# A change to a kernel

A Trainium2 kernel in raw Bass. Each change is traced through the code before it is run; then its result is given, and at the end why.

## The inputs

From the reference program:

~~~python
D_MODEL = 1024
BATCH = 1
SEQ = 1024
DEPTH = 2
GRID_W = 64
CTX_LEN = 256
D_MIX = 1024
HEAD_DIM = 64
EPS = 1e-6
A_GROUPS = 4
A_WIDTH = A_GROUPS * HEAD_DIM
CHUNK = 128
B_HEADS = 8
B_KV_HEADS = 2
B_GROUP = B_HEADS // B_KV_HEADS
B_WIDTH = B_HEADS * HEAD_DIM
B_KV_WIDTH = B_KV_HEADS * HEAD_DIM
Q_BLOCK = 128
ATTN_SCALE = HEAD_DIM ** -0.5
ROPE_THETA = 10000.0
HALF_ROT = HEAD_DIM // 2
ROPE_FREQS = HALF_ROT // 2
C_HEADS = 4
C_WIDTH = C_HEADS * HEAD_DIM
M_CHUNK = 128
F_BIAS_LO = 3.0
F_BIAS_HI = 6.0
SPLIT_SIZES = (A_WIDTH, A_WIDTH, A_WIDTH,
               B_WIDTH, B_KV_WIDTH, B_KV_WIDTH, B_WIDTH,
               C_WIDTH, C_WIDTH, C_WIDTH, C_WIDTH, C_WIDTH, 4 * C_HEADS)
D_IN = 3 * A_WIDTH + 2 * B_WIDTH + 2 * B_KV_WIDTH + 5 * C_WIDTH + 4 * C_HEADS
DEPTH_2 = 1
GLA_HEADS = 4
GLA_DK = 128
GLA_DV = 256
GLA_RANK = 16
GLA_TAU = 16.0
GLA_CHUNK = 64
GLA_QK = GLA_HEADS * GLA_DK
GLA_V = GLA_HEADS * GLA_DV
RET_HEADS = 4
RET_DK = 128
RET_DV = 256
def setup_inputs(seed=0):
    out = dict(first_inputs(seed))
    for name, value in second_inputs(seed + 1).items():
        if name != "x":
            out[name + "_2"] = value
    return out
def setup_inputs(seed=0):
    import zlib
    import numpy as np
    out = dict(_drawn_inputs(seed))
    spreads = {}
    factors = {'b_s': 8.0,
     'g_q': 8.0,
     'g_k': 8.0,
     'g_head': 5.52,
     'b_router_group_2': 3.547,
     'b_router_expert_2': 3.763}
    for name, (base, spread) in spreads.items():
        noise = np.random.default_rng([zlib.crc32(name.encode()), seed]).standard_normal(out[name].shape)
        drawn = base * np.exp(spread * noise) if base else spread * noise
        out[name] = __import__('jax').numpy.asarray(drawn.astype(out[name].dtype))
    for name, factor in factors.items():
        out[name] = (out[name] * factor).astype(out[name].dtype)
    return out
~~~

## The kernel

This version passes the check below. Parts that the changes do not touch are left out, as marked.

~~~python
from contextlib import ExitStack
import numpy as np
import concourse.bass as bass
from concourse import mybir
F32 = mybir.dt.float32
I32 = mybir.dt.int32
U32 = mybir.dt.uint32
ALU = mybir.AluOpType
ACT = mybir.ActivationFunctionType
AX = mybir.AxisListType.X
NC_T = 2
NL_T = 8
# ... lines 13 to 24 left out
        self.sem, self.step, self.n, self.at, self.counted = sem, step, 0, {}, False
    def by(self, *key):
        self.n += self.step
        assert self.at.setdefault(key, self.n) == self.n, key
        return self.sem, self.step
    def of(self, *key):
        return self.sem, (self.at[key] if self.counted else self.at.get(key, 1))
# ... lines 32 to 53 left out
def mid(ap, n):
    p, m = ap.shape
    return ap.unsqueeze(1).broadcast_to([p, n, m])
# ... lines 57 to 59 left out
        ins = e.matmul(out, l, r, start=(i == 0), stop=(i == n - 1))
    return ins
def turn(e, pairs, idn):
    for o, i in pairs:
        ins = e.transpose(o, i, idn)
    return ins
def tile(t):
    return slice(t * 128, (t + 1) * 128)
def half(g):
    return slice(g * 512, (g + 1) * 512)
# ... lines 70 to 87 left out
    before = None
# ... lines 89 to 92 left out
        before = u
    next(before, None)
    next(before, None)
def program(nc, I, out):
    with ExitStack() as ctx:
# ... lines 98 to 106 left out
        def signal(name, step=1):
# ... lines 108 to 116 left out
        P = [psum[:, i, :] for i in range(8)]
# ... lines 118 to 133 left out
        al = Arena(arena)
        ident, ones, sel4, bsel, small = al(128), al(128), al(4, 128), al(128), al(64)
# ... lines 136 to 166 left out
        proj, turned, prod = signal("pe_projected"), signal("pe_turned"), signal("pe_multiplied")
        acop, aexp, arst = signal("a_copied"), signal("a_exponentials"), signal("a_rstd")
        vsta, vcop, vmul = signal("v_statistics"), signal("v_copied"), signal("v_products")
        gmul = signal("g_products")
        const_in, stage_in = landed("constants_landed"), landed("stage_constants_landed")
# ... lines 172 to 187 left out
        def sp_setup(e):
            for dst, src in ((ident, I["k_ident"]),
# ... lines 190 to 193 left out
                e.dma_start(dst, src).then_inc(*const_in.by(const_in.n))
# ... lines 195 to 241 left out
        def v_ada_mod(e, n, g, bank):
            dst = (MODs[0], MODs[1], MOD2)[n]
# ... lines 244 to 246 left out
        al.at = top
# ... lines 248 to 333 left out
        al.at = keep
# ... lines 335 to 349 left out
        def pe_gm(e, l):
# ... lines 351 to 354 left out
            for p in range(NT // 2 + 1):
# ... lines 356 to 368 left out
                if p:
                    for t in gm_pair(l, p - 1):
                        x_ = vu[:, t % 4, :]
# ... lines 372 to 378 left out
        def a_gm(e, l):
            for p in range(NT // 2 + 1):
# ... lines 381 to 400 left out
                if p < NT // 2:
                    for t in (2 * p, 2 * p + 1):
                        e.wait_ge(*proj.of("gm1", l, t))
                        e.activation(KV[:, t, :], P[t % 2][:, 256:512], ACT.Copy).then_inc(*acop.by("kv", l, t))
                        if t in tiles_of(l):
# ... lines 406 to 411 left out
                            e.activation(vu[:, t % 4, :], P[2 + t % 2], ACT.Copy).then_inc(*acop.by("gmx", l, t))
        def v_gm_tile(e, l, t):
            x_ = vu[:, t % 4, :]
# ... lines 415 to 424 left out
            e.tensor_tensor(t1, t1, x_, ALU.mult).then_inc(*vmul.by("gmarg", l, t))
# ... lines 426 to 474 left out
        al.at = keep
# ... lines 476 to 487 left out
        def qk_parts(t, kind):
            n = 2 if kind == "k" else 8
            x_ = KV[:, t, 0:128] if kind == "k" else qs[:, t % 4, :]
            y_, z_, st = t1b[:, t % 2, 0:64 * n], t2b[:, t % 2, 0:64 * n], stb[:, t % 2, 0:n]
# ... lines 492 to 522 left out
        def a_qk(e, l):
            def norm(t, kind):
                n, x_, y_, z_, st = qk_parts(t, kind)
# ... lines 526 to 528 left out
            for p in range(NT // 2 + 1):
                ts, before = (2 * p, 2 * p + 1), (2 * p - 2, 2 * p - 1)
                if p < NT // 2:
                    for t in ts:
                        if t in tiles_of(l):
# ... lines 534 to 536 left out
                            e.activation(qs[:, t % 4, :], P[t % 2], ACT.Copy).then_inc(*acop.by("q", l, t))
                if p:
                    for t in before:
                        e.wait_ge(*turned.of("k", l, t))
                        e.activation(kT[:, :, tile(t)], P[2 + t % 2][:, 0:256].rearrange("p (g t) -> p g t", g=2),
                                     ACT.Copy).then_inc(*acop.by("kT", l, t))
# ... lines 543 to 559 left out
        def g_qk(e, l):
            def part(t, kind):
                n, x_, y_, z_, st = qk_parts(t, kind)
# ... lines 563 to 566 left out
                e.tensor_tensor(y_, x_, x_, ALU.mult).then_inc(*gmul.by("sq", l, t, kind))
# ... lines 568 to 584 left out
        def v_qk(e, l):
            e.wait_ge(*stage_in.of("qk", l))
            def part(t, kind):
                n, x_, y_, z_, st = qk_parts(t, kind)
# ... lines 589 to 664 left out
        al.at = mark
# ... lines 666 to 697 left out
        def pe_att(e, l):
# ... lines 699 to 703 left out
            def turn_P(u, g):
                take(g % 2)
                n = att_tiles(l, u) * 128
                turn(e, [(P[5 + g % 2][:, tile(2 * j + r)], Pm[:, u % 2, r * n + (2 * g + j) * 128:r * n + (2 * g + j + 1) * 128])
                         for j in range(2) for r in range(2)], ident).then_inc(*turned.by("P", l, u, g))
                bank_free[g % 2] = copied_P(l, u, g)
            def turn_values(u):
                e.wait_ge(*acop.of("values", l, u))
                take(1)
                turn(e, [(P[6][:, 0:128], Of[:, u % 2, :])], ident).then_inc(*turned.by("values", l, u))
                bank_free[1] = vmul.of("att", l, u)
            for u in range(len(units) + 2):
                if u < len(units):
# ... lines 717 to 720 left out
                    for r, a_, b_ in score_parts(l, u):
# ... lines 722 to 725 left out
                        if (r, b_) in ((0, T), (0, n - 256), (1, 256)) or n < T:
                            ins.then_inc(*prod.by("scores", l, u, r, b_))
# ... lines 728 to 760 left out
        def v_att(e, l):
            units = att_units(l)
            for u in range(len(units) + 2):
# ... lines 764 to 778 left out
                if 0 < u <= len(units):
                    for g in range(3, att_tiles(l, u - 1) // 2):
                        e.wait_ge(*turned.of("P", l, u - 1, g))
                        e.tensor_copy(PT[:, half(g)], P[5 + g % 2]).then_inc(*vcop.by("PT", l, u - 1, g))
# ... lines 783 to 797 left out
        def a_att(e, l):
            units = att_units(l)
            for u in range(len(units) + 1):
                if u:
                    for g in range(min(3, att_tiles(l, u - 1) // 2)):
                        e.wait_ge(*turned.of("P", l, u - 1, g))
                        e.activation(PT[:, half(g)], P[5 + g % 2], ACT.Copy).then_inc(*acop.by("PT", l, u - 1, g))
# ... lines 805 to 807 left out
                        e.wait_ge(*turned.of("P", l, u - 2, att_tiles(l, u - 2) // 2 - 1))
# ... lines 809 to 812 left out
                if u:
# ... lines 814 to 817 left out
                    e.activation(Of[:, v % 2, :], P[7][:, 0:128], ACT.Copy).then_inc(*acop.by("values", l, v))
        al.at = keep
# ... lines 820 to 825 left out
        al.at = top
# ... lines 827 to 868 left out
        def pe_ml_keys(e, l, t):
# ... lines 870 to 875 left out
            turn(e, [(P[4 + i][:, tile(j)], kc[:, t, tile(j)]) for j in range(2)], ident).then_inc(*turned.by("mlk", l, t))
        def a_ml(e, l):
            for t in range(NT + 1):
                if t < NT:
# ... lines 880 to 887 left out
                    e.activation(graw[:, i, :], P[2 + i][:, 0:256], ACT.Copy).then_inc(*acop.by("mlg", l, t))
# ... lines 889 to 893 left out
            for t in range(NT):
                e.wait_ge(*proj.of("ml4", l, t))
                e.activation(kc[:, t, :], P[t % 2][:, 0:256], ACT.Copy, scale=0.125).then_inc(*acop.by("mlk", l, t))
# ... lines 897 to 1099 left out
        def v_step(e, l, d, n):
            c, cs, full, full1 = step_of(l, d, n)
            p0, p1, pO = P[4 * d:4 * d + 3]
            pr, s_ = (p0, p1), scst[:, d, :]
# ... lines 1104 to 1136 left out
            if full:
# ... lines 1138 to 1143 left out
                if second(d, n) is None:
                    e.tensor_tensor(H3, n3[:, :, 0:64], bc(s_[:, 0:4], 64), ALU.mult).then_inc(*vmul.by("h", l, d, n))
# ... lines 1146 to 1152 left out
            if full and second(d, n) is not None:
                e.wait_ge(*gmul.of("sq", l, d, n))
                vo.seq(e, e.tensor_reduce(s_[:, 4:8], sqb[:, d, :].rearrange("p (h n) -> p h n", h=4), AX, ALU.add))
                e.tensor_scalar(s_[:, 4:8], s_[:, 4:8], 1.0 / 64, 1e-6, ALU.mult, ALU.add).then_inc(*vsta.by("hn", l, d, n))
        def a_step(e, l, d, n):
# ... lines 1158 to 1167 left out
            if full and second(d, n) is not None:
                s_ = scst[:, d, 4:8]
                e.wait_ge(*vsta.of("hn", l, d, n))
                ao.seq(e, e.activation(s_, s_, ACT.Ln))
                e.activation(s_, s_, ACT.Exp, scale=-0.5).then_inc(*arst.by("hn", l, d, n))
        def g_step(e, l, d, n):
# ... lines 1174 to 1181 left out
            if full and second(d, n) is not None:
                e.wait_ge(*vmul.of("h", l, d, n))
                if n and second(d, n - 1) is not None and full1:
                    e.wait_ge(*vsta.of("hn", l, d, n - 1))
                e.tensor_tensor(sqb[:, d, :], HF[:, c, :], HF[:, c, :], ALU.mult).then_inc(*gmul.by("sq", l, d, n))
            yield
            if full and second(d, n) is not None:
                H3 = HF[:, c, :].rearrange("p (h n) -> p h n", h=4)
                e.wait_ge(*arst.of("hn", l, d, n))
# ... lines 1191 to 1202 left out
        al.at = top
        yT = al(8, T)
        al.at = keep
# ... lines 1206 to 1259 left out
        def v_gate_diag(e, l, n):
            for q in range(2):
# ... lines 1262 to 1264 left out
                e.tensor_tensor(dg[:, q], mid(ident, 4), bc(cols, 128), ALU.mult).then_inc(*vsta.by("gate_row", l, n, q))
        def a_gate_rows(e, l, n):
            for q in range(2):
                e.wait_ge(*prod.of("gate_row", l, n, q))
                e.activation(gtr[:, gates_of(l)[n], half(q)], grow_bank(n, q), ACT.Copy).then_inc(*acop.by("gate_row", l, n, q))
# ... lines 1270 to 1282 left out
        def a_row(e, key, dst, n, banks):
            for j in range(n):
                e.wait_ge(*prod.of(*key, j))
                e.activation(dst[:, tile(j)], banks[j % len(banks)][:, 0:128], ACT.Copy).then_inc(*acop.by(*key, j))
# ... lines 1287 to 1341 left out
        def a_out(e, l):
# ... lines 1343 to 1348 left out
            def stats(key, t, src, s_):
# ... lines 1350 to 1352 left out
                e.activation(sqo, src, ACT.Square, accum_out=s_).then_inc(*arst.by(key + "s", l, t))
            def root(key, t, s_):
                e.wait_ge(*vsta.of(key, l, t))
                ao.seq(e, e.activation(s_, s_, ACT.Ln))
                e.activation(s_, s_, ACT.Exp, scale=-0.5).then_inc(*arst.by(key, l, t))
# ... lines 1358 to 1391 left out
        def v_out(e, l):
# ... lines 1393 to 1397 left out
            def mean(key, t, s_):
                e.wait_ge(*arst.of(key + "s", l, t))
                e.tensor_scalar(s_, s_, 1.0 / 1024, 1e-6, ALU.mult, ALU.add).then_inc(*vsta.by(key, l, t))
# ... lines 1401 to 1406 left out
            else:
                for u in range(NC_T):
                    s_ = sso[:, 1, u:u + 1]
                    mean("nin", u, s_)
                    e.wait_ge(*arst.of("nin", l, u))
                    e.tensor_scalar(Y[:, u, :], Y[:, u, :], s_, None, ALU.mult).then_inc(*vmul.by("norm", l + 1, u))
# ... lines 1413 to 1447 left out
        al.at = top
        xnT_2 = al(8, T)
        mask_at = al.at - 1024
        lmask, AF = al(8, 128), al(8)
        work = al.at
        OT, Yc = al(8, 1024), al(8, 1024)
# ... lines 1454 to 1457 left out
        al.at = work
        BF, BB, VT, KT, QT = [0, 0], [0, 0], [0, 0], [0, 0], [0, 0]
# ... lines 1460 to 1463 left out
        E, KF, KDF, KDB, WLR = al(T), al(2, 128), al(2, 128), al(2, 128), al(2, 128)
# ... lines 1465 to 1484 left out
        def due(g, slots, after=0):
            return [(h, i) for h in range(4) for i, s in enumerate(slots) if SLOTS * h + s + after == g]
        def due_next(g, slots, after=0):
# ... lines 1488 to 1501 left out
        def sp_gla_const(e):
# ... lines 1503 to 1508 left out
            e.dma_start(lmask, I["k_lmask"]).then_inc(*stage_in.by("lmask"))
            for t in tiles_of(1):
                e.wait_ge(*stored[t % 2].of(1, t))
        def sp_gla(e):
# ... lines 1513 to 1527 left out
            e.dma_start(OT[:, 0:6, :], OTD).then_inc(*ot_in.by("gla"))
# ... lines 1529 to 1539 left out
        def pe_lr_turn(e, t):
# ... lines 1541 to 1543 left out
            turn(e, [(P[3][0:32, 128:256], lrs[:, t % 2, :])], ident).then_inc(*turned.by("lr", t))
        def a_lr(e, t):
# ... lines 1546 to 1548 left out
            e.activation(lrs[:, t % 2, :], P[3][:, 0:32], ACT.Copy).then_inc(*acop.by("lr", t))
        def a_lr_turned(e, t):
            e.wait_ge(*turned.of("lr", t))
            e.activation(LRT[0:32, tile(t)], P[3][0:32, 128:256], ACT.Copy).then_inc(*acop.by("lrT", t))
        def pe_gla_z(e, h, i):
            d, n = divmod(i, 3)
            a_, b_ = COLS3[n]
# ... lines 1556 to 1561 left out
            e.matmul(P[6][:, 0:b_ - a_], WLR[0:32, d, :], LRT[0:32, a_:b_], start=True, stop=True).then_inc(*proj.by("z", h, i))
# ... lines 1563 to 1581 left out
        def v_gla_decay(e, h, i):
            d, n = divmod(i, 3)
            b_ = (BF, BB)[d][h % 2]
# ... lines 1585 to 1589 left out
            for c in range(5 * n - 5, 5 * n):
                v_, e_ = b_[:, tile(c)], E[:, tile(c)]
                if d:
                    v_, e_ = v_[:, ::-1], e_[:, ::-1]
# ... lines 1594 to 1600 left out
        def a_gla_end(e, h, i):
            b_, order = BB[h % 2], back_order()
# ... lines 1603 to 1636 left out
        def pe_gla_turn(e, h, f):
            t, b = back_order()[f], tile_bank(f)
            e.wait_ge(*acop.of("gla", h, f))
            turn(e, [(b[:, tile(1)], tmb[:, f % 2, 128:256])] +
                 ([(b[:, tile(0)], tmb[:, f % 2, 0:128])] if t >= NC_T else []), ident).then_inc(*turned.by("gla", h, f))
# ... lines 1642 to 1656 left out
        def pe_gla_kdb(e, h, n):
# ... lines 1658 to 1661 left out
            turn(e, [(P[5][:, 0:128], E[:, tile(c)])], ident).then_inc(*turned.by("kdb", h, n))
        def a_gla_kdb(e, h, n):
            e.wait_ge(*turned.of("kdb", h, n))
            e.activation(KDB[:, n % 2, :], P[5][:, 0:128], ACT.Copy).then_inc(*acop.by("kdb", h, n))
# ... lines 1666 to 1669 left out
        def v_gla_back(e, h, n):
            c, dst = back_order()[n], back_state(h, n + 1)
            e.wait_ge(*prod.of("back", h, n))
            if n == 0:
                e.tensor_copy(dst, P[5][:, 256:512]).then_inc(*vsta.by("back", h, n))
# ... lines 1675 to 1678 left out
        def a_gla_forth_end(e, h, c):
            b_ = BF[h % 2]
# ... lines 1681 to 1691 left out
        def pe_gla_kdf(e, h, c):
# ... lines 1693 to 1699 left out
            turn(e, [(P[4][:, 0:128], KF[:, c % 2, :])], ident).then_inc(*turned.by("kdf", h, c))
        def a_gla_kdf(e, h, c):
            e.wait_ge(*turned.of("kdf", h, c))
            e.activation(KDF[:, c % 2, :], P[4][:, 0:128], ACT.Copy).then_inc(*acop.by("kdf", h, c))
# ... lines 1704 to 1706 left out
        def v_gla_forth(e, h, c):
            dst = Sf[:, (c + 1) % 2, :]
            e.wait_ge(*prod.of("forth", h, c))
            if c == 0:
                e.tensor_copy(dst, P[4][:, 256:512]).then_inc(*vsta.by("forth", h, c))
# ... lines 1712 to 1780 left out
        def v_gla_scores(e, h, s):
            hf, n = s // 8, s % 8 - 1
            ac3 = gla_half(h, hf)[4]
            if n < 0:
                e.wait_ge(*prod.of("diagonal", h, hf))
                if not (h or hf):
                    e.wait_ge(*stage_in.of("lmask"))
# ... lines 1788 to 1818 left out
        def a_gla_gate(e, h, c):
            if c % 2 == 0:
# ... lines 1821 to 1823 left out
                e.activation(gz, P[6].rearrange("p (a b) -> p a b", a=2), ACT.Copy).then_inc(*acop.by("gg", h, (c - NC_T) // 2))
# ... lines 1825 to 1880 left out
        def pe_gla_out_turn(e, h, c):
# ... lines 1882 to 1885 left out
            turn(e, [(P[4][:, tile(j)], tm[:, c % 2, tile(j)]) for j in range(2)], ident).then_inc(*turned.by("gla_o", h, c))
        def a_gla_out(e, h, c):
            ts, i = tile(c - NC_T), c % 2
            e.wait_ge(*turned.of("gla_o", h, c))
            if h < 3:
                dst = ost[:, i, :].rearrange("p (j t) -> p j t", j=2)
                if h or c >= NC_T + 2:
                    e.wait_ge(*(ot_out[i].of(h, c - 2) if c >= NC_T + 2 else ot_out[i].of(h - 1, NT - 2 + i)))
            else:
                dst = OT[:, 6:8, ts]
                for j in range(2):
                    e.wait_ge(*ot_out[j].of(2, NT - 2 + j))
            e.activation(dst, P[4][:, 0:256].rearrange("p (j t) -> p j t", j=2), ACT.Copy).then_inc(*acop.by("gla_o", h, c))
# ... lines 1899 to 1996 left out
        al.at = ret_work
# ... lines 1998 to 2049 left out
        al.at = ret_work
# ... lines 2051 to 2131 left out
        def v_ret_in(e, h):
            order = back_order()
            vo.seq(e, e.memset(Sfr[:, 0, :], 0.0))
            for p in range(NT + 1):
# ... lines 2136 to 2139 left out
                if NC_T <= p < NT:
# ... lines 2141 to 2143 left out
                    e.tensor_tensor(ty.rearrange("p (a d) -> p a d", a=2), tmr[:, i, :].rearrange("p (a d) -> p a d", a=2),
                                    mid(rope2[:, i, 0:128], 2), ALU.mult).then_inc(*vsta.by("ret_rope", h, p))
# ... lines 2146 to 2222 left out
        def pe_ret_turn(e, h, c):
# ... lines 2224 to 2227 left out
            turn(e, [(P[6 + i][:, tile(j)], tmr[:, i, tile(j)]) for j in range(2)], ident).then_inc(*turned.by("ret_o", h, c))
# ... lines 2229 to 2257 left out
        def v_ret_out(e, h):
            e.wait_ge(*stage_in.of("ret", h))
            v_ret_scores(e, h, NC_T)
            for c in range(NC_T, NT):
                i = c % 2
                g_, o_, s1, s2 = ggr[:, i, :], tmr[:, i, :], rst2[:, 4 * i:4 * i + 1], rst2[:, 4 * i + 1:4 * i + 2]
# ... lines 2264 to 2266 left out
                v_logsig(e, g_, P[5][:, 0:256], g_).then_inc(*vsta.by("ret_gate", h, c))
                e.wait_ge(*aexp.of("ret_gates", h, c))
                e.tensor_tensor(g_, P[5][:, 0:256], g_, ALU.mult).then_inc(*vmul.by("ret_gate", h, c))
# ... lines 2270 to 2279 left out
                e.scalar_tensor_tensor(o_, o_, s2, g_, ALU.mult, ALU.mult).then_inc(*vmul.by("ret_o", h, c))
        def a_ret_turn(e, h, c):
            e.wait_ge(*turned.of("ret_o", h, c))
            e.activation(OT[:, 2 * h:2 * h + 2, tile(c - NC_T)], P[6 + c % 2][:, 0:256].rearrange("p (j t) -> p j t", j=2),
                         ACT.Copy).then_inc(*acop.by("ret_oT", h, c))
        def a_ret_out(e, h):
            for c in range(NC_T, NT):
# ... lines 2287 to 2296 left out
                e.activation(o_, P[2 + i][:, 0:256], ACT.Copy, accum_out=s1).then_inc(*acop.by("ret_o", h, c))
# ... lines 2298 to 2334 left out
        al.at = ret_work
        gtr2, xr2, sq2, ss2 = al(1024), al(2, 1024), al(1024), al(NL_T)
        dgs["gate_row2"] = al(2, 128)
        XO = xnT_2.rearrange("p k t -> p (k t)")[:, 0:8192].rearrange("p (t n) -> p t n", t=8)
        gtr3 = xnT_2.rearrange("p k t -> p (k t)")[:, 8192:9216]
        def sp_out2(e):
            load_w(e, ("out2", 0), I["w_out2"][0], 512, proj.of("merge_m", "br", 0, 7))
            load_w(e, ("out2", 1), I["w_out2"][1], 512, proj.of("merge_b", "br", 1, 7))
            all_met(e, ("merged", "br"))
            for t in range(NL_T):
                if t >= 2:
                    e.wait_ge(*vmul.of("out2x", t - 2, 1))
                e.dma_start(xr2[:, t % 2, :], X2[tile(t), :]).then_inc(*rows_in[t % 2].by("res2", t))
            e.wait_ge(*acop.of("gate_row2", 7))
            sp_route(e)
# ... lines 2350 to 2355 stand in the diff
            e.wait_ge(*acop.of("gate_row2", 7))
            for t in range(NL_T):
                for h in range(2):
                    if t >= 4:
                        e.wait_ge(*(vcop if h else acop).of("y2", t - 4))
                    turn(e, [(P[2 * (t % 4) + h][:, tile(j)], Yc[:, t, tile(4 * h + j)]) for j in range(4)], ident
# ... lines 2362 to 2368 stand in the diff
                            e.wait_ge(*vmul.of("out2g", t - 2, g))
                        else:
# ... lines 2371 to 2383 stand in the diff
            for t in range(NL_T):
                e.wait_ge(*turned.of("y2", t, 0))
                for j in range(4):
                    ins = e.activation(OT[:, j, tile(t)], P[2 * (t % 4)][:, tile(j)], ACT.Copy)
                ins.then_inc(*acop.by("y2", t))
            for t in range(NL_T + 1):
                if t:
# ... lines 2391 to 2397 stand in the diff
                    s_ = ss2[:, t:t + 1]
                    e.wait_ge(*vmul.of("out2x", t, 1))
                    if t:
                        e.wait_ge(*arst.of("out2s", t - 1))
                    e.activation(sq2, XO[:, t, :], ACT.Square, accum_out=s_).then_inc(*arst.by("out2s", t))
                    e.wait_ge(*vsta.of("out2", t))
                    ao.seq(e, e.activation(s_, s_, ACT.Ln))
                    e.activation(s_, s_, ACT.Exp, scale=-0.5).then_inc(*arst.by("out2", t))
        def v_out2(e):
            v_row(e, ("gate_row2",), MOD2[:, 16:24, 0], 8)
# ... lines 2408 to 2412 left out
            e.wait_ge(*acop.of("gate_row2", 7))
            for t in range(NL_T + 1):
                if t < NL_T:
                    for g in range(2):
                        e.wait_ge(*proj.of("out2", t, g))
                        e.tensor_tensor(XO[:, t, half(g)], P[2 * (t % 2) + g], gtr2[:, half(g)], ALU.mult
                                        ).then_inc(*vmul.by("out2g", t, g))
                        e.wait_ge(*rows_in[t % 2].of("res2", t))
                        e.wait_ge(*vmul.of("out2g", t, g))
                        e.tensor_tensor(XO[:, t, half(g)], XO[:, t, half(g)], xr2[:, t % 2, half(g)], ALU.add
                                        ).then_inc(*vmul.by("out2x", t, g))
                if t:
# ... lines 2425 to 2431 stand in the diff
                    s_ = ss2[:, t:t + 1]
                    e.wait_ge(*arst.of("out2s", t))
                    e.tensor_scalar(s_, s_, 1.0 / 1024, 1e-6, ALU.mult, ALU.add).then_inc(*vsta.by("out2", t))
# ... lines 2435 to 2448 stand in the diff
        sl = sel4.rearrange("p a b -> p (a b)")
        s8, ints = sl[:, 0:96].rearrange("p (a b) -> p a b", a=12), sl[:, 96:264].bitcast(I32)
        sidx, gidx, widx, base = ints[:, 0:32], ints[:, 32:64], ints[:, 64:96], ints[:, 96:168]
        w12, eps = s8[:, 9:11, :], sl[:, 272:273]
# ... lines 2453 to 2455 left out
        def sp_route(e):
            e.dma_start(br, I["b_router"].partition_broadcast(128)).then_inc(*stage_in.by("b_router"))
            e.dma_start(rev, I["k_rev"]).then_inc(*stage_in.by("k_rev"))
            e.dma_start(tri, I["k_tri"]).then_inc(*stage_in.by("k_tri"))
            e.dma_start(iota, I["k_iota"]).then_inc(*stage_in.by("k_iota"))
# ... lines 2461 to 2476 stand in the diff
            e.matmul(b[:, 0:256], ones, PS[:, 0:8, :].rearrange("p t x -> p (t x)"), start=False, stop=True)
            ins = e.matmul(b[:, 256:288], ones, PS[:, 8, :], start=True, stop=True)
            ins.then_inc(*prod.by("ranks"))
            e.wait_ge(*vsta.of("gate_row3"))
            for j in range(8):
                ins = e.matmul(P[6 + j // 4][:, tile(j % 4)], ones, dg3[:, j, :], start=True, stop=True)
            ins.then_inc(*prod.by("gate_row3"))
            e.wait_ge(*vmul.of("slots"))
            for n in range(16):
# ... lines 2486 to 2494 stand in the diff
            e.activation(s8[:, 8, :], s8[:, 8, :], ACT.Exp).then_inc(*aexp.by("second"))
            e.wait_ge(*prod.of("gate_row3"))
# ... lines 2497 to 2503 stand in the diff
                    for a in range(m):
                        ins = e.memset(dst[:, i, :].rearrange("p (a b) -> p a b", b=m)[:, :, a], float(at[i][a]))
            ins.then_inc(*gmul.by("places"))
# ... lines 2507 to 2509 left out
            go.seq(e, e.tensor_tensor(dl, dl, rb, ALU.subtract))
            e.wait_ge(*stage_in.of("route"))
            for j in range(2):
                e.tensor_scalar(tk[:, j, :], tokid, 1.0 + 1024 * j, None, ALU.add)
            e.tensor_scalar(thr, iota[:, 0:16], 64.0, 64.0, ALU.mult, ALU.add).then_inc(*gmul.by("tables"))
        def v_weights(e):
            def step(ins):
                vo.seq(e, ins)
            e.wait_ge(*aexp.of("gx"))
# ... lines 2519 to 2525 left out
        def v_route(e):
            def step(ins):
                vo.seq(e, ins)
            def pick_first(oh, val, vmax, n, r_, t_):
                step(e.tensor_tensor(oh, val, bc(vmax, n), ALU.is_equal))
                step(e.tensor_tensor(oh, oh, mid(r_, 8), ALU.mult))
                step(e.tensor_reduce(t_, oh, AX, ALU.max))
# ... lines 2533 to 2545 stand in the diff
            e.tensor_tensor(gx, gl, bc(s8[:, 0, :], 4), ALU.subtract).then_inc(*vsta.by("gx"))
            step(e.tensor_scalar(go_, go_, -1.0, 1e30, ALU.add, ALU.mult))
            em4 = em.rearrange("p t (g x) -> p (t g) x", g=4)
            el4 = em2.rearrange("p t (g x) -> p (t g) x", g=4)
            step(e.tensor_copy(em2, el))
            step(e.tensor_tensor(em4, el4, bc(go_.rearrange("p t g -> p (t g)"), 8), ALU.add))
            step(e.tensor_reduce(s8[:, 4, :], em, AX, ALU.max))
            pick_first(oh1, em, s8[:, 4, :], 32, rev[:, 4:36], s8[:, 5, :])
            step(e.scalar_tensor_tensor(em2, oh1, -3e30, em, ALU.mult, ALU.add))
            step(e.tensor_reduce(s8[:, 6, :], em2, AX, ALU.max))
            pick_first(oh2, em2, s8[:, 6, :], 32, rev[:, 4:36], s8[:, 7, :])
            step(e.tensor_tensor(MS, oh1, oh2, ALU.add))
            step(e.memset(PS[:, 0, :], 0.0))
            for t in range(8):
                ins = e.tensor_tensor(PS[:, t + 1, :], PS[:, t, :], MS[:, t, :], ALU.add)
                if t < 7:
                    step(ins)
            ins.then_inc(*vsta.by("chosen"))
            e.tensor_tensor(s8[:, 8, :], s8[:, 6, :], s8[:, 4, :], ALU.subtract).then_inc(*vsta.by("second"))
            for j in range(8):
# ... lines 2566 to 2571 stand in the diff
            step(e.tensor_copy(C, P[4][:, 256:288]))
            step(e.tensor_tensor(cx, bc(C, 14), mid(thr[:, 1:15], 32), ALU.is_gt))
            step(e.tensor_reduce(nx, cx, AX, ALU.add))
            step(e.tensor_scalar(fr, C, 64.0, None, ALU.is_le))
# ... lines 2576 to 2589 stand in the diff
            step(e.tensor_tensor(tmp, mid(Fi, 16), bc(q_, 32), ALU.is_le))
            step(e.tensor_reduce(s_, tmp, AX, ALU.add))
            step(e.tensor_scalar(g_, b_, 2.0, None, ALU.is_ge))
            step(e.tensor_tensor(d_, s_, e_, ALU.subtract))
            step(e.tensor_tensor(d_, d_, g_, ALU.mult))
            step(e.tensor_tensor(s_, e_, d_, ALU.add))
            step(e.scalar_tensor_tensor(row, b_, -64.0, r_, ALU.mult, ALU.add))
            step(e.tensor_scalar(z_, b_, 0.0, 64.0, ALU.is_equal, ALU.mult))
            step(e.tensor_tensor(row, row, z_, ALU.add))
            step(e.tensor_tensor(SL, mid(iota, 16), bc(row, 128), ALU.is_equal))
            step(e.tensor_tensor(BL, mid(iota[:, 0:32], 16), bc(s_, 32), ALU.is_equal))
            e.tensor_tensor(BL, BL, bc(tk.rearrange("p j t -> p (j t)"), 32), ALU.mult).then_inc(*vmul.by("slots"))
            step(e.tensor_scalar(rq, Fi, -1.0, None, ALU.add))
            step(e.tensor_tensor(cmp, mid(Xi, 32), bc(rq, 32), ALU.is_le))
            step(e.tensor_reduce(xe, cmp, AX, ALU.add))
            step(e.tensor_scalar(vx, xe, 31.5, None, ALU.is_lt))
            step(e.tensor_tensor(vx, vx, fr, ALU.mult))
# ... lines 2607 to 2613 stand in the diff
            v_weights(e)
            e.wait_ge(*prod.of("slots"))
            step(e.tensor_scalar(gs[:, 2, :], P[5][:, 0:NB], 0.0, 4096.0, ALU.is_equal, ALU.mult))
            step(e.scalar_tensor_tensor(gs[:, 0, :], P[5][:, 0:NB], -1.0, gs[:, 2, :], ALU.add, ALU.add))
            step(e.tensor_scalar(gs[:, 1, :], gs[:, 0, :], 1024.0, -1024.0, ALU.is_ge, ALU.mult))
            step(e.tensor_tensor(gs[:, 1, :], gs[:, 1, :], gs[:, 0, :], ALU.add))
            step(e.tensor_copy(ints[:, 0:64].rearrange("p (a b) -> p a b", a=2), gs[:, 0:2, :]))
        xb = [Yc[:, 2 + i, :].rearrange("p (k t) -> p k t", k=8) for i in range(2)]
        yo = [Yc[:, 4 + i, :] for i in range(2)]
        hd = [Yc[:, 0, 256 * i:256 * i + 256] for i in range(2)]
        hT = [Yc[:, 0, 512 + 256 * i:768 + 256 * i].rearrange("p (f t) -> p f t", f=2) for i in range(2)]
# ... lines 2625 to 2631 stand in the diff
                if n >= 4:
                    e.wait_ge(*prod.of("down", n - 4, 1))
                e.dma_start(arena[:, at_dn[n % 4]:at_dn[n % 4] + 2048], I["w_dn"][tile(n), :]).then_inc(*dn_in[n % 4].by(n))
        def rows_of(table, n):
# ... lines 2636 to 2641 left out
        def g_further_up(e, n):
            if n >= 2:
                e.wait_ge(*proj.of("up", n - 2))
            e.indirect_dma_start(guO[:, n % 2, :], None, I["w_gu"], rows_of(widx, n), bounds_check=4095, oob_is_err=False
                                 ).then_inc(*xgu_in[n % 2].by(n))
        def g_further_down(e, n):
            if n >= 2:
# ... lines 2649 to 2661 stand in the diff
                    g_gather(e, n + 2)
                if n:
                    m = n - 1
                    e.wait_ge(*vcop.of("down", m, 1))
                    e.indirect_dma_start(YB, rows_of(sidx, m), yo[m % 2], None, bounds_check=2047, oob_is_err=False
                                         ).then_inc(*yb_out[m % 2].by(m))
                if n + 2 < NB:
                    g_further_up(e, n + 2)
                if n + 1 < NB:
                    g_further_down(e, n + 1)
# ... lines 2672 to 2678 left out
        def pe_up(e, n):
            gu, x_, b = weight(("gu", n), 512), xb[n % 2], P[2 + n % 2]
# ... lines 2681 to 2691 left out
        def pe_hidden(e, n):
# ... lines 2693 to 2696 left out
            turn(e, [(b[:, tile(f)], hd[i][:, tile(f)]) for f in range(2)], ident).then_inc(*turned.by("hidden", n))
# ... lines 2698 to 2780 left out
        def sp_final(e):
# ... lines 2782 to 2784 left out
            for t in range(NL_T):
                e.dma_start(Yc[:, t, :], YB[tile(t), :]).then_inc(*y1_in[t].by(t))
                e.dma_start(OT[:, t, :], YB[tile(NL_T + t), :]).then_inc(*y2_in[t].by(t))
                if t == 0:
                    e.dma_start(nfr, I["norm_final"].partition_broadcast(128)).then_inc(*stage_in.by("nfr"))
            for t in range(NL_T):
                e.wait_ge(*vmul.of("final", t))
                e.dma_start(out[tile(t), :], Yc[:, t, :]).then_inc(*fin_out.by(t))
            e.wait_ge(*fin_out.of(NL_T - 1))
        def a_final(e):
            for i in range(NL_T + 2):
                if i < NL_T:
                    e.wait_ge(*y1_in[i].of(i))
                    e.activation(Yc[:, i, :], Yc[:, i, :], ACT.Copy, scale=w12[:, 0, i:i + 1]).then_inc(*acop.by("first", i))
# ... lines 2799 to 2922 left out
        def gpsimd(e):
# ... lines 2924 to 2941 left out
            g_merge(e, "bg")
            meet(e, "g", ("merged", "bg"))
            g_ret(e)
            meet(e, "g", ("ret",))
# ... lines 2946 to 2951 stand in the diff
        def sync(e):
            sp_setup(e)
            sp_rows_in(e)
# ... lines 2955 to 2981 left out
def second_inputs(r, x):
# ... lines 2983 to 2990 left out
    gq, gk, gv, gg, lf, lb, rq, rk, rv, rg, mg, mr = part
# ... lines 2992 to 3018 left out
def _constants():
# ... lines 3020 to 3037 left out
    row, col = (tok // 64).astype(np.float32), (tok % 64).astype(np.float32)
# ... lines 3039 to 3138 left out
~~~

## The check

Each version is built for the chip and then run in the instruction-level simulator with its race detector on. The run must end, and the outputs must be finite and agree with the reference within bounds. A version can fail by a data race, a semaphore race, a deadlock, NaN or inf, wrong values, a read of memory that it has not written, or a refusal by the build. The simulator fills memory that was never written with NaN and refuses most reads of bytes that still belong to an earlier tile.

## Change 1, to the kernel above

~~~diff
--- before.py
+++ after.py
@@ -2350,6 +2350,8 @@
             for t in range(NL_T):
                 e.wait_ge(*vmul.of("hn", t))
                 e.dma_start(HN[tile(t), :], Yc[:, t, :]).then_inc(*hn_out[t].by(t))
+        def logit(t):
+            return P[6 + t // 4][:, 64 * (t % 4):64 * (t % 4) + 36]
         def pe_out2(e):
             w = [weight(("out2", g), 512) for g in range(2)]
             pe_row(e, ("gate_row2",), 8, P[0:4])
@@ -2362,7 +2364,7 @@
                          ).then_inc(*turned.by("y2", t, h))
             e.wait_ge(*acop.of("y2", 7))
             e.wait_ge(*vcop.of("y2", 7))
-            for t in range(NL_T + 1):
+            for t in range(NL_T + 2):
                 if t < NL_T:
                     for g in range(2):
                         if t >= 2:
@@ -2371,13 +2373,22 @@
                             e.wait_ge(*w_ready(("out2", g)))
                         mm(e, P[2 * (t % 2) + g], [(OT[:, k, tile(t)], w[g][:, k, :]) for k in range(8)]
                            ).then_inc(*proj.by("out2", t, g))
-                if t:
+                if t >= 2:
+                    u = t - 2
+                    if u == 0:
+                        e.wait_ge(*stage_in.of("route"))
+                    e.wait_ge(*acop.of("hn", u))
+                    e.wait_ge(*vcop.of("hn", u))
+                    for k in range(8):
+                        ins = e.matmul(logit(u), OT[:, k, tile(u)], wr[:, k, :], start=(k == 0), stop=(k == 7))
+                    ins.then_inc(*proj.by("logits", u))
+                if 1 <= t <= NL_T:
                     u = t - 1
                     e.wait_ge(*vmul.of("hn", u))
                     for h in range(2):
-                        if u >= 2:
-                            e.wait_ge(*(vcop if h else acop).of("hn", u - 2))
-                        turn(e, [(P[4 + 2 * (u % 2) + h][:, tile(j)], Yc[:, u, tile(4 * h + j)]) for j in range(4)], ident
+                        if u:
+                            e.wait_ge(*(vcop if h else acop).of("hn", u - 1))
+                        turn(e, [(P[4 + h][:, tile(j)], Yc[:, u, tile(4 * h + j)]) for j in range(4)], ident
                              ).then_inc(*turned.by("hn", u, h))
         def a_out2(e):
             a_row(e, ("gate_row2",), gtr2, 8, P[0:4])
@@ -2391,7 +2402,7 @@
                     u = t - 1
                     e.wait_ge(*turned.of("hn", u, 0))
                     for j in range(4):
-                        ins = e.activation(OT[:, j, tile(u)], P[4 + 2 * (u % 2)][:, tile(j)], ACT.Identity,
+                        ins = e.activation(OT[:, j, tile(u)], P[4][:, tile(j)], ACT.Identity,
                                            bias=MOD2[:, 24 + j, 0:1], scale=AF[:, j:j + 1])
                     ins.then_inc(*acop.by("hn", u))
                 if t < NL_T:
@@ -2425,7 +2436,7 @@
                     u = t - 1
                     e.wait_ge(*turned.of("hn", u, 1))
                     for j in range(4):
-                        ins = e.tensor_scalar(OT[:, 4 + j, tile(u)], P[5 + 2 * (u % 2)][:, tile(j)],
+                        ins = e.tensor_scalar(OT[:, 4 + j, tile(u)], P[5][:, tile(j)],
                                               AF[:, 4 + j:5 + j], MOD2[:, 28 + j, 0:1], ALU.mult, ALU.add)
                     ins.then_inc(*vcop.by("hn", u))
                 if t < NL_T:
@@ -2435,14 +2446,15 @@
                     e.wait_ge(*arst.of("out2", t))
                     e.tensor_scalar(Yc[:, t, :], XO[:, t, :], s_, None, ALU.mult).then_inc(*vmul.by("hn", t))
         al.at = ret_work
-        em, em2, OH, go_, gx, LG, PS = al(8, 32), al(8, 32), al(2, 8, 32), al(8, 4), al(8, 4), al(8, 36), al(9, 32)
-        MS, R, C, nx, fr, Xi, Fi, xst, rq, xe, vx, wf, zero = al(8, 32), al(8, 32), *[al(32) for _ in range(11)]
-        pj, bs, gs, tmp, cb, cx = al(10, 16), al(2, 36), al(3, 32), al(16, 32), al(16, 15), al(32, 14)
+        em, em2, OH, go_, LG, PS = al(8, 32), al(8, 32), al(2, 8, 32), al(8, 4), al(8, 36), al(9, 32)
+        MS, R, C, nx, fr, Xi, Fi, xst, rq, xe, wf, zero = al(8, 32), al(8, 32), *[al(32) for _ in range(10)]
+        pj, tmp, cb, cx = al(10, 16), al(16, 32), al(16, 15), al(32, 14)
         cmp = arena[:, ret_work:ret_work + 1024].rearrange("p (a b) -> p a b", a=32)
         assert al.at <= ret_work + 4096
         al.at = ret_work + 4104
         wr, br, rev, tri, iota, tokid, tk, thr = al(8, 36), al(36), al(36), al(128), al(128), al(8), al(2, 8), al(16)
-        rb, dl, lgT, BL, SL, dg3 = al(2, 36), al(2, 36), al(512), al(16, 32), al(16, 128), lmask
+        rb, dl, BL, SL, dg3 = al(2, 36), al(2, 36), al(16, 32), al(16, 128), lmask
+        gx, vx, bs, gs = al(8, 4), al(32), al(2, 36), al(3, 32)
         assert al.at <= ret_work + 8192
         al.at = ret_work
         guO, XG = al(2, 4096), al(3, 1024)
@@ -2461,16 +2473,6 @@
             e.dma_start(tokid, I["k_tokid"]).then_inc(*stage_in.by("k_tokid"))
             e.dma_start(wr, I["w_router"]).then_inc(*stage_in.by("route"))
         def pe_route(e):
-            e.wait_ge(*stage_in.of("route"))
-            e.wait_ge(*acop.of("hn", NL_T - 1))
-            e.wait_ge(*vcop.of("hn", NL_T - 1))
-            for k in range(8):
-                for g in range(2):
-                    ins = e.matmul(P[0][64 * g:64 * g + 36, :], wr[:, k, :], OT[:, k, half(g)], start=(k == 0), stop=(k == 7))
-            ins.then_inc(*proj.by("logits"))
-            e.wait_ge(*acop.of("logits"))
-            e.wait_ge(*vcop.of("logits"))
-            turn(e, [(P[1][:, tile(j)], lgT[:, tile(j)]) for j in range(4)], ident).then_inc(*turned.by("logits"))
             b = P[4]
             e.wait_ge(*vsta.of("chosen"))
             e.matmul(b[:, 0:256], tri, MS.rearrange("p t x -> p (t x)"), start=True, stop=False)
@@ -2486,9 +2488,6 @@
                 ins = e.matmul(P[5][:, 0:NB], SL[:, n, :], BL[:, n, :], start=(n == 0), stop=(n == 15))
             ins.then_inc(*prod.by("slots"))
         def a_route(e):
-            e.wait_ge(*proj.of("logits"))
-            e.wait_ge(*gmul.of("lgT"))
-            e.activation(lgT[0:36, :], P[0][0:36, :], ACT.Copy).then_inc(*acop.by("logits"))
             e.wait_ge(*vsta.of("gx"))
             e.activation(gx, gx, ACT.Exp).then_inc(*aexp.by("gx"))
             e.wait_ge(*vsta.of("second"))
@@ -2497,7 +2496,6 @@
             for g in range(2):
                 e.activation(gtr3[:, half(g)], P[6 + g], ACT.Copy)
         def g_route(e):
-            e.memset(lgT, 0.0).then_inc(*gmul.by("lgT"))
             for at, dst in (((at_gu[first_gu:] + at_gu[:first_gu], at_dn), rb), ((at_xgu, at_xdn), dl)):
                 for i in range(2):
                     m = len(at[i])
@@ -2533,13 +2531,10 @@
                 step(e.tensor_tensor(oh, oh, bc(t_, n), ALU.is_equal))
             oh1, oh2 = OH[:, 0], OH[:, 1]
             e.wait_ge(*stage_in.of("route"))
-            e.wait_ge(*gmul.of("lgT"))
-            e.wait_ge(*proj.of("logits"))
-            e.tensor_copy(lgT[64:100, :], P[0][64:100, :]).then_inc(*vcop.by("logits"))
+            e.wait_ge(*proj.of("logits", NL_T - 1))
             gl, el = LG[:, :, 0:4], LG[:, :, 4:36]
-            e.wait_ge(*turned.of("logits"))
             for g in range(2):
-                step(e.tensor_tensor(LG[:, 4 * g:4 * g + 4, :], P[1].rearrange("p (t x) -> p t x", t=4)[:, :, 64 * g:64 * g + 36],
+                step(e.tensor_tensor(LG[:, 4 * g:4 * g + 4, :], P[6 + g][:, 0:256].rearrange("p (t x) -> p t x", t=4)[:, :, 0:36],
                                      mid(br, 4), ALU.add))
             step(e.tensor_reduce(s8[:, 0, :], gl, AX, ALU.max))
             pick_first(go_, gl, s8[:, 0, :], 4, rev[:, 0:4], s8[:, 1, :])
@@ -2566,6 +2561,10 @@
                 ins = e.tensor_scalar(dg3[:, j, :], ident, MOD2[:, 40 + j, 0:1], None, ALU.mult)
             ins.then_inc(*vsta.by("gate_row3"))
             step(e.memset(zero, 0.0))
+            r_, e_, x_, b_, q_, s_, g_, d_, row, z_ = [pj[:, n, :] for n in range(10)]
+            OHf = OH.rearrange("p j t x -> p (j t) x")
+            step(e.tensor_tensor(tmp, OHf, mid(iota[:, 0:32], 16), ALU.mult))
+            step(e.tensor_reduce(e_, tmp, AX, ALU.add))
             e.wait_ge(*gmul.of("tables"))
             e.wait_ge(*prod.of("ranks"))
             step(e.tensor_copy(R, P[4][:, 0:256].rearrange("p (t x) -> p t x", t=8)))
@@ -2576,14 +2575,11 @@
             step(e.tensor_tensor_scan(Xi, nx, zero, 0.0, ALU.add, ALU.add))
             step(e.tensor_tensor_scan(Fi, fr, zero, 0.0, ALU.add, ALU.add))
             step(e.tensor_tensor(xst, Xi, nx, ALU.subtract))
-            r_, e_, x_, b_, q_, s_, g_, d_, row, z_ = [pj[:, n, :] for n in range(10)]
-            OHf = OH.rearrange("p j t x -> p (j t) x")
             tmp2, OH2 = tmp.rearrange("p (j t) x -> p j (t x)", j=2), OH.rearrange("p j t x -> p j (t x)")
             step(e.tensor_tensor(tmp2, OH2, mid(R.rearrange("p t x -> p (t x)"), 2), ALU.mult))
             step(e.tensor_reduce(r_, tmp, AX, ALU.add))
-            for dst, by in ((e_, iota[:, 0:32]), (x_, xst)):
-                step(e.tensor_tensor(tmp, OHf, mid(by, 16), ALU.mult))
-                step(e.tensor_reduce(dst, tmp, AX, ALU.add))
+            step(e.tensor_tensor(tmp, OHf, mid(xst, 16), ALU.mult))
+            step(e.tensor_reduce(x_, tmp, AX, ALU.add))
             step(e.tensor_tensor(cb, bc(r_, 15), mid(thr[:, 0:15], 16), ALU.is_ge))
             step(e.tensor_reduce(b_, cb, AX, ALU.add))
             step(e.scalar_tensor_tensor(q_, b_, -2.0, x_, ALU.add, ALU.add))
@@ -2607,7 +2603,7 @@
             step(e.tensor_scalar(wf, vx, -8192.0, 8192.0, ALU.mult, ALU.add))
             step(e.scalar_tensor_tensor(wf, xe, 128.0, wf, ALU.mult, ALU.add))
             step(e.tensor_scalar(wf, wf, tokid[:, 0:1], None, ALU.add))
-            step(e.tensor_copy(widx, wf))
+            e.tensor_copy(widx, wf).then_inc(*vsta.by("further"))
             step(e.tensor_tensor(bs[:, :, 0:32], mid(vx, 2), dl[:, :, 0:32], ALU.mult))
             step(e.tensor_tensor(bs[:, :, 0:32], bs[:, :, 0:32], rb[:, :, 0:32], ALU.add))
             step(e.tensor_copy(base.rearrange("p (a b) -> p a b", a=2)[:, :, 0:32], bs[:, :, 0:32]))
@@ -2625,7 +2621,7 @@
         sg = [Yc[:, 1, 256 * i:256 * i + 256] for i in range(2)]
         def sp_experts(e):
             freed = [proj.of("merge_m", "br", 1, 7), proj.of("out2", 7, 0), proj.of("out2", 7, 1)]
-            e.wait_ge(*proj.of("logits"))
+            e.wait_ge(*proj.of("logits", NL_T - 1))
             for n in range(NB):
                 load_w(e, ("gu", n), I["w_gu"][tile(n), :].rearrange("p (k n) -> p k n", k=8), 512,
                        freed[n] if n < 3 else proj.of("up", n - 3))
@@ -2649,13 +2645,15 @@
                 e.wait_ge(*prod.of("down", n - 2, 1))
             e.indirect_dma_start(arena[:, at_xdn[n % 2]:at_xdn[n % 2] + 2048], None, I["w_dn"], rows_of(widx, n),
                                  bounds_check=4095, oob_is_err=False).then_inc(*xdn_in[n % 2].by(n))
-        def g_experts(e):
+        def g_first(e):
             for t in range(NL_T):
                 e.wait_ge(*hn_out[t].of(t))
+            e.wait_ge(*vsta.of("further"))
+            g_further_up(e, 0)
+            g_further_down(e, 0)
+        def g_experts(e):
             g_gather(e, 0)
             g_gather(e, 1)
-            g_further_up(e, 0)
-            g_further_down(e, 0)
             g_further_up(e, 1)
             for n in range(NB + 1):
                 if n + 2 < NB:
@@ -2946,6 +2944,7 @@
             g_merge(e, "br")
             meet(e, "g", ("merged", "br"))
             g_route(e)
+            g_first(e)
             meet(e, "g", ("routed",))
             g_experts(e)
             meet(e, "g", ("experts",))
~~~

### Trace

**1.** The diff, hunk by hunk.
- `logit(t)` names P[6 + t//4], columns 64·(t%4) to +36.
- The `pe_out2` loop grows from 9 to 10 trips. For t >= 2 it adds waits on `stage_in.of("route")` and on both `hn` copies, then eight matmuls of OT tile u with `wr` into P[6]/P[7].
- The `hn` transposes now use only P[4]/P[5], with waits on u-1. `a_out2` and `v_out2` read P[4] and P[5].
- Allocation: `lgT` is dropped, and `gx, vx, bs, gs` move above ret_work + 4104.
- `pe_route`, `a_route`, `g_route` and `v_route` lose the logits matmul, the lgT memset and copies, and the transpose. LG now comes from P[6]/P[7].
- `e_` is computed earlier in `v_route`.
- The `widx` copy now increments `vsta "further"`. `sp_experts` waits on `("logits", 7)`.
- `g_first` issues further up/down 0 ahead of the "routed" meeting.

**2.** Banks in the `pe_out2` loop. Before it, y2 used P[2·(t%4)+h], which is P[0] to P[7]. `acop.of("y2", 7)` and `vcop.of("y2", 7)` drain all of them. out2 uses P[2·(t%2)+g], P[0] to P[3]. The transposes for u use P[4] and P[5]. For u = 1 the PE waits `acop.of("hn", 0)` and `vcop.of("hn", 0)`, so the previous readers are done. P[6] and P[7] have no reader until `v_route`. No bank conflict appears here.

**3.** Accumulation in the shared bank. Tiles 0 to 3 share P[6], and each opens with `start=(k == 0)`. The Trainium skill's PSUM page says that this clears the bits of the whole bank on the written quadrants, but not the data. Tile 0's eight matmuls all precede tile 1's first, and matmuls complete in program order, so no open group is cut. Columns 0-35, 64-99, 128-163 and 192-227 are disjoint. The read `[:, 0:256]` viewed as (4, 64) and cut `0:36` picks exactly those columns. Values hold.

**4.** Who writes `wr` before the first logits matmul? `sp_route` does, with `e.dma_start(wr, I["w_router"]).then_inc(*stage_in.by("route"))`. The PE waits `stage_in.of("route")` at u = 0, so the data would be present. The address, ret_work + 4104, overlaps the gate_row2 diagonal (4104 to 4360), and SP waits `acop.of("gate_row2", 7)` first. The bytes are ordered. Remaining question: when does SP reach that DMA?

**5.** SP order in `sp_out2`: two weight loads, `all_met`, then the loop
`if t >= 2: e.wait_ge(*vmul.of("out2x", t - 2, 1))`, `e.dma_start(xr2[:, t % 2, :], ...)`
for t = 0 to 7, then the gate_row2 wait, and only then `sp_route(e)`. To leave the loop SP must issue t = 7, which needs out2x of tile 5.

**6.** Hand run of the PE.
- t = 0: out2 0 into P[0], P[1].
- t = 1: out2 1 into P[2], P[3], then transposes of u = 0 after `vmul.of("hn", 0)`.
- t = 2: waits `out2g` 0, issues out2 2. The new branch has u = 0 and executes `e.wait_ge(*stage_in.of("route"))`. The PE queue stands there. out2 3 is behind it in the same program.

**7.** Hand run of Vector. Tiles 0, 1 and 2 receive `proj.of("out2", t, g)`, their xr2 rows and thus out2x 0, 1 and 2. At t = 3, Vector first handles `hn` for u = 2 only after out2 3 in its trip: the trip opens with `e.wait_ge(*proj.of("out2", t, g))` for t = 3. That projection has not been issued. out2x 3 never happens.

**8.** Hand run of SP. t = 0 and 1 are free, t = 2 needs out2x 0, t = 3 needs out2x 1, t = 4 needs out2x 2. All are met. t = 5 needs `vmul.of("out2x", 3, 1)`, which does not come. SP stops at t = 5, so `sp_route` is never issued and stage_in never gets its route increment.

**9.** Can another increment satisfy the wait? `of` returns the count registered by `by("route")`, which stands after b_router, k_rev, k_tri, k_iota and k_tokid in the same function. `by` adds a step each time and returns a rising total. These six DMAs are all behind SP's stop, so the total stays short. The cycle is PE (route) → SP (out2x 3) → Vector (out2 3) → PE. Timing has no part in it. In the old code the route wait stood in `pe_route`, after all out2 projections.

**10.** Other places: space. From ret_work + 4104: wr 288, br 36, rev 36, tri 128, iota 128, tokid 8, tk 16, thr 16, rb 72, dl 72, BL 512, SL 2048, gx 32, vx 32, bs 72, gs 96. That is 3592 columns, ending at 7696 against the limit 8192. It fits.

**11.** `g_first` writes guO[:, 0, :], ret_work to ret_work + 4096, while Vector is still in `v_route`. After "further" the printed lines read vx, dl, rb, bs, gs and P[5], all outside that range. The body of `v_weights` is left out. `g_further_down(0)` writes at `at_xdn[0]`, whose address is left out. dg3 (lmask) may still be read for gate_row3 then, but no printed line places xdn on it. This stays open and comes after the stop.

**12.** P[6]/P[7] reuse by gate_row3: the PE waits `vsta.of("gate_row3")`, which Vector signals after both LG reads. P[4] for ranks waits on `chosen`. Both close.

**13.** Weighing. The three-engine cycle of steps 6 to 9 rests on printed lines only, holds on every schedule and comes before anything in `pe_route`, `a_route` and `v_route`. The open point of step 11 would need execution past it. The forecast is a deadlock, with PE at its third out2 trip, SP at residual row 5 and Vector at out2 tile 3.

Verdict before the run: it deadlocks (chance of passing: 3 in 100).

### Result

The version deadlocked.

~~~text
DeadlockException: Deadlock detected!
simulate(): machine quiescent with 19 timeline(s) still parked — deadlock:
  core 0 I-12469: parked on SemWait { wait: SyncWait { sync_type: semaphore, id: 121, ant_name: Some("stage_constants_landed"), wait_mode: sem_ge_imm, wait_value: Some(688), wait_reg: None }, receive_overhead_ns: 12 }
  core 0 I-24590: parked on SemWait { wait: SyncWait { sync_type: semaphore, id: 111, ant_name: Some("pe_turned"), wait_mode: sem_ge_imm, wait_value: Some(872), wait_reg: None }, receive_overhead_ns: 7 }
  core 0 I-31341: parked on SemWait { wait: SyncWait { sync_type: semaphore, id: 111, ant_name: Some("pe_turned"), wait_mode: sem_ge_imm, wait_value: Some(871), wait_reg: None }, receive_overhead_ns: 8 }
[cut]
~~~

## Trying a fix

Steps 6, 8 and 9 hold the fault: PE's route wait is `stage_constants_landed` 688. The `pe_turned` waits, 871 and 872, fit ACT and Vector at `hn` tile 1, so Vector parks one trip earlier than step 7 says. The message is cut before SP. Issuing `sp_route` early keeps the interleaving.

~~~diff
--- before.py
+++ after.py
@@ -2346,6 +2346,7 @@
                     e.wait_ge(*vmul.of("out2x", t - 2, 1))
                 e.dma_start(xr2[:, t % 2, :], X2[tile(t), :]).then_inc(*rows_in[t % 2].by("res2", t))
-            e.wait_ge(*acop.of("gate_row2", 7))
-            sp_route(e)
+                if t == 2:
+                    e.wait_ge(*acop.of("gate_row2", 7))
+                    sp_route(e)
             for t in range(NL_T):
                 e.wait_ge(*vmul.of("hn", t))
~~~

`sp_route` now needs only out2x of tile 0 and the gate row, both reached before PE's route wait, so the cycle opens. The semaphore order inside `stage_in` is unchanged, and the constants end at ret_work + 4728, clear of `gtr2`, `xr2`, `sq2` and `ss2`. The remaining risk is step 11: `g_first` may overwrite bytes still in use at `at_xdn[0]`, whose address is left out, or in `v_weights`. Chance of passing: 80 in 100.

The patched version passed the check.

The run confirms that the cycle is cured and `g_first` kept; the patched version was not run on a chip. Nothing of the change is given up. The cause cites step 9 as holding, and its cycle is real, but the label of its edge "Vector (out2 3) → PE" repeats step 7's slip: Vector waits for PE's transposes of `hn` tile 1, which stand behind the route wait, before it comes to out2 3. "needs only out2x of tile 0 and the gate row" leaves out `all_met` and the `load_w` waits. The risk at `at_xdn[0]` and in `v_weights` was a guess at left-out lines.

## Why change 1 failed

The rule comes from the code: each queue meets its waits in program order, so a load behind a wait cannot serve what that wait depends on. Before change 1, the route wait stood in `pe_route`, after all out2 work. The Trainium skill's page on debugging hangs lists unsatisfiable semaphore waits as a cause, so a chip would hang too (not run).

The trace in hindsight. Steps 5, 6 and 8 decided it: PE at the route wait, SP at row 5. Step 7 is false in where Vector stops, "At t = 3, Vector first handles `hn` for u = 2 only after out2 3": it already parks in trip 2 on `turned.of("hn", 1, 1)`. Step 9's edge "Vector (out2 3) → PE" and step 13's "Vector at out2 tile 3" repeat this. Step 9 also says that `by` "returns a rising total": it records that total in `self.at` and returns only the semaphore and the step, and `of` gives the total to the wait; the conclusion stands. The space sum of 3592, ending at 7696, recounts correctly. Step 11 rested on left-out lines (`v_weights`, `at_xdn`); the patched version keeps `g_first`, so for the simulator that doubt is closed, for a chip it is not run. No second fault was claimed.

To carry over. When a consumer is moved earlier into a pipelined loop, check where the issuing queue places the load it waits for, and whether that queue must first pass waits that depend on work behind the moved consumer's wait, in the same trip or a later one. Follow each engine to its first unmet wait within the trip.
